# A change to a kernel

A Trainium2 kernel in Tile. Each change is traced through the code before it is run; then its result is given, and at the end why.

## The inputs

From the reference program:

~~~python
D_MODEL = 2048
BATCH = 1
SEQ = 512
DEPTH = 1
GRID_W = 64
CTX_LEN = 256
FOURIER_GROUPS = 4
FOURIER_GROUP_W = 128
FOURIER_W = FOURIER_GROUPS * FOURIER_GROUP_W
MLA_HEADS = 8
Q_RANK = 512
KV_RANK = 256
QK_NOPE = 128
QK_ROPE = 64
QK_HEAD = QK_NOPE + QK_ROPE
V_HEAD = 128
ROPE_THETA = 10000.0
AXIS_PAIRS = QK_ROPE // 4
Q_BLOCK = 128
CONV_W = 512
CONV_K = 3
N_BRANCH = 3
D_FF = ((8 * D_MODEL // 3 + 255) // 256) * 256
N_MOD = 6
RMS_EPS = 1e-6
OFF_F = 0
OFF_CQ = OFF_F + FOURIER_W
OFF_CKV = OFF_CQ + Q_RANK
OFF_KR = OFF_CKV + KV_RANK
OFF_CX = OFF_KR + QK_ROPE
OFF_CB = OFF_CX + CONV_W
OFF_CC = OFF_CB + CONV_W
OFF_G = OFF_CC + CONV_W
N_IN = OFF_G + N_BRANCH * D_MODEL
kernel_name = "hybrid_fourier_mla_shortconv_dit"
_first_inputs = setup_inputs
_narrow_inputs = setup_inputs
~~~

The reference program's inputs, by name, type and shape:

~~~text
x: float32 [1, 512, 2048]
c: float32 [1, 2048]
ctx: float32 [1, 256, 2048]
c_ctx: float32 [2048]
w_ada: float32 [1, 2048, 12288]
b_ada: float32 [1, 12288]
norm_mix: float32 [1, 2048]
norm_ffn: float32 [1, 2048]
w_in: float32 [1, 2048, 9024]
b_gate: float32 [1, 6144]
q_a_norm: float32 [1, 512]
kv_a_norm: float32 [1, 256]
w_uq: float32 [1, 512, 1536]
w_ukv: float32 [1, 256, 2048]
q_norm: float32 [1, 192]
k_norm: float32 [1, 192]
w_f_out: float32 [1, 512, 2048]
w_mla_out: float32 [1, 1024, 2048]
conv_w: float32 [1, 3, 512]
w_conv_out: float32 [1, 512, 2048]
w_out: float32 [1, 2048, 2048]
w_ffn_gate: float32 [1, 2048, 5632]
w_ffn_up: float32 [1, 2048, 5632]
w_ffn_down: float32 [1, 5632, 2048]
~~~

## The kernel

This version passes the check below. Parts that the changes do not touch are left out, as marked.

~~~python
import math
from contextlib import ExitStack
import concourse.bass as bass
import concourse.tile as tile
from concourse import mybir
from concourse.masks import make_identity
from concourse._compat import with_exitstack
F32 = mybir.dt.float32
F32R = mybir.dt.float32r
BF16 = mybir.dt.bfloat16
AF = mybir.ActivationFunctionType
ALU = mybir.AluOpType
AX = mybir.AxisListType
PS = bass.MemoryType.PSUM
DR = bass.MemoryType.DRAM
P = 128
T = 512
D = 2048
KT = D // P
NCTX = 256
DFF = 5632
H = 8
NOPE = 128
ROPE = 64
KEYS = T + NCTX
OFF_CQ, OFF_CKV, OFF_CX, OFF_CB, OFF_CC, OFF_G = 512, 1024, 1344, 1856, 2368, 2880
EPS = 1e-6
@with_exitstack
def hybrid_block(ctx: ExitStack, tc: tile.TileContext, I, out):
# ... lines 30 to 32 left out
    w_uq, w_ukv = I["w_uq"][0], I["w_ukv"][0]
    const = ctx.enter_context(tc.tile_pool(name="const", bufs=1))
    tmp = ctx.enter_context(tc.tile_pool(name="tmp", bufs=3))
    small = ctx.enter_context(tc.tile_pool(name="small", bufs=2))
    ypool = ctx.enter_context(tc.tile_pool(name="ypool", bufs=8))
    dram = ctx.enter_context(tc.tile_pool(name="dram", bufs=1, space=DR))
    padr = ctx.enter_context(tc.tile_pool(name="padr", bufs=1, side="right"))
    for pool, n in ((const, 56), (padr, 56)):
        pad = pool.tile([P, n], F32, name="pad")
        nc.gpsimd.memset(pad, 0.0)
    def t2(name="t2"):
        return tmp.tile([P, 512], F32, tag="t2", name=name)
    def yt(name, dt):
        return ypool.tile([P, 2, 512], dt, tag="yt", name=name)
    def tk(t):
        return slice(t * P, (t + 1) * P)
    def split_load(src, a, n):
        raw = stage.tile([P, a, n], F32, tag="raw", name="raw")
        nc.sync.dma_start(raw, src)
        hi = stage.tile([P, a, n], F32R, tag="whi", name="whi")
        lo = stage.tile([P, a, n], F32R, tag="wlo", name="wlo")
        nc.scalar.copy(hi, raw)
        nc.vector.tensor_tensor(lo, raw, hi.bitcast(F32), op=sub)
        return hi, lo
    def wblk(w, k0, nk, c0, n):
        return split_load(w[k0 * P:(k0 + nk) * P, c0:c0 + n].rearrange("(k p) n -> p k n", p=P), nk, n)
    def mm3(ps, a, b, start, stop):
        nc.tensor.matmul(ps, a[0], b[0], start=start, stop=False)
        nc.tensor.matmul(ps, a[1], b[0], start=False, stop=False)
        nc.tensor.matmul(ps, a[0], b[1], start=False, stop=stop)
    def split_to(hi, lo, src):
        nc.scalar.copy(hi, src)
        nc.vector.tensor_tensor(lo, src, hi.bitcast(F32), op=sub)
    ident = const.tile([P, P], F32, name="ident")
    make_identity(nc, ident)
    ones = const.tile([P, P], F32, name="ones")
    nc.vector.memset(ones, 1.0)
    mhalf = const.tile([P, 8], F32, name="mhalf")
    nc.vector.memset(mhalf, -0.5)
    cols = const.tile([P, P], F32, name="cols")
    cols2 = const.tile([P, P], F32, name="cols2")
    C_C, C_CC, C_NM, C_NF, C_BG, C_QA, C_KVA, C_QN, C_KN = 0, 16, 32, 48, 64, 112, 116, 118, 119
    C2_BA, C2_CW = 0, 96
    def rsq(dst, v):
        nc.gpsimd.tensor_tensor(dst, v, mhalf[:, :v.shape[-1]], op=ALU.pow)
    silc = const.tile([P, 32], F32, name="silc")
    modc = const.tile([P, 4, 16], F32, name="modc")
    a2 = const.tile([P, 16], F32, name="a2")
    AL = const.tile([P, KT, 2], F32, name="AL")
    SH = const.tile([P, KT, 2], F32, name="SH")
    gqk = const.tile([P, 1], F32, name="gqk")
    st_q = const.tile([P, 4], F32, name="st_q")
    rcq = const.tile([P, 4], F32, name="rcq")
    rcq2 = const.tile([P, 4], F32, name="rcq2")
    st_kv = const.tile([P, 6], F32, name="st_kv")
    rkv = const.tile([P, 6], F32, name="rkv")
    rkv2 = const.tile([P, 6], F32, name="rkv2")
    krss = const.tile([P, 6], F32, name="krss")
    krot = const.tile([P, 6, ROPE], F32, name="krot")
    spx = [dram.tile([P, 2, 512], F32, name=f"spx{i}") for i in range(8)]
    spa = [dram.tile([P, 512], F32, name=f"spa{i}") for i in range(KT)]
    spg = [dram.tile([P, 512], F32, name=f"spg{i}") for i in range(KT)]
    spn = [[dram.tile([P, 2, 512], F32, name=f"spn{c}_{i}") for i in range(8)] for c in range(3)]
    spf = [dram.tile([P, 4, 256], F32, name=f"spf{i}") for i in range(DFF // 256)]
    actx = ExitStack()
    actp = actx.enter_context(tc.tile_pool(name="act1", bufs=16, reuse_waits="tile"))
    stage = actx.enter_context(tc.tile_pool(name="stage1", bufs=3, reuse_waits="tile"))
    sx = ExitStack()
    spool = sx.enter_context(tc.tile_pool(name="spool", bufs=6, reuse_waits="tile"))
    rx = ExitStack()
    rawpool = rx.enter_context(tc.tile_pool(name="rawpool", bufs=5, side="right", reuse_waits="tile"))
    psx = ExitStack()
    psp = psx.enter_context(tc.tile_pool(name="ps0", bufs=5, space=PS, reuse_waits="tile"))
    def bank(tag, name, bufs):
        return psp.tile([P, 512], F32, tag=tag, name=name, bufs=bufs)
    def act(name, dt):
        return actp.tile([P, 2, 512], dt, tag="act", name=name)
    order = ExitStack()
    order.enter_context(tc.manual_schedule(engines={mybir.EngineType.SP}))
    xs = small.tile([P, 4, 2], F32, name="xs", bufs=1)
    xT = [yt(f"xT{i}", F32) for i in range(8)]
    def load_tok(src, nt, half, ss, poolf):
        r = []
        for t in range(nt):
            x = poolf()
            nc.sync.dma_start(x, src[t * P:(t + 1) * P, half * 1024:(half + 1) * 1024])
            r.append(x)
        tok_stats(r, half, ss)
        return r
    def tok_stats(r, half, ss):
        for t, x in enumerate(r):
            junk = tmp.tile([P, 1024], BF16, tag="junk", name="junk", bufs=1)
            nc.scalar.activation(junk, x, AF.Square, accum_out=ss[:, t, half:half + 1])
    xr_ = [load_tok(I["x"][0], 4, 0, xs, lambda: spool.tile([P, 1024], F32, tag="s", name="xtok")),
           load_tok(I["x"][0], 4, 1, xs, lambda: actp.tile([P, 1024], F32, tag="act", name="xtok"))]
    rows = t2("rows")
    rows2 = t2("rows2")
    def load_rows(dst, r0, ap, n):
        (nc.scalar if dst is rows else nc.gpsimd).dma_start(dst[r0:r0 + n, :P], ap)
# ... lines 132 to 142 left out
    def x_tr(half):
        r = xr_[half]
        for k in range(8):
            kt = half * 8 + k
            pt = bank("tp", "ptx", 2)
            for t in range(4):
                nc.tensor.transpose(pt[:, t * P:(t + 1) * P], r[t][:, k * P:(k + 1) * P], ident)
            if half == 0 or k % 2 == 0:
                nc.vector.tensor_copy(xT[kt // 2][:, kt % 2], pt)
            else:
                nc.scalar.copy(xT[kt // 2][:, kt % 2], pt)
# ... lines 154 to 162 left out
    cst = [actp.tile([P, 8, P], F32R, tag="act", name=f"cst{i}") for i in range(2)]
# ... lines 164 to 170 left out
    def bcast_rows(dst, rs, n):
        pt = bank("tp", "ptb", 2)
        for t in range(n):
            dg = small.tile([P, P], F32, tag="dg", name="dg", bufs=2)
            nc.vector.tensor_scalar(dg, ident, rs[:, t:t + 1], None, op0=mul)
            nc.tensor.matmul(pt[:, t * P:(t + 1) * P], ones, dg, start=True, stop=True)
        nc.vector.tensor_copy(dst, pt[:, :n * P])
    def row_rstd(ss, n, width):
        ms = small.tile([P, 8], F32, tag="ms", name="ms")
        nc.vector.tensor_tensor(ms[:, :n], ss[:, :, 0], ss[:, :, 1], op=add)
        nc.vector.tensor_scalar(ms[:, :n], ms[:, :n], 1.0 / width, EPS, op0=mul, op1=add)
        rs = small.tile([P, 8], F32, tag="rs", name="rs")
        rsq(rs[:, :n], ms[:, :n])
        return rs
    rbc = spool.tile([P, 512], F32, tag="rbc", name="rbc", bufs=1)
# ... lines 186 to 190 left out
    rbc_c = spool.tile([P, NCTX], F32, tag="rbcc", name="rbc_c", bufs=1)
    POOL_UNITS = (0, 2, 4)
    fps = [bank("ps", f"fps{t}", 5) for t in range(4)]
    fq = []
    def f_step(n=1):
        for _ in range(n):
            if fq:
                c, j, t, fw = fq.pop(0)
                mm3(fps[t], (hh[c][:, j, tk(t)], hl[c][:, j, tk(t)]), fw,
                    c == 0 and j == 0, c == 7 and j == 1)
    for c in range(8):
        gv = bank("gv", "gv", 1) if c % 2 else bank("ps", "gv", 5)
        late = []
        for k2 in range(8):
            if k2 % 2:
                raw = stage.tile([P, 2, 2, 256], F32, tag="raw", name="raws")
            else:
                raw = rawpool.tile([P, 2, 2, 256], F32, tag="raws", name="raws", bufs=4)
# ... lines 209 to 212 left out
            hi = stage.tile([P, 2, 512], F32R, tag="whi", name="whi")
            lo = stage.tile([P, 2, 512], F32R, tag="wlo", name="wlo")
# ... lines 215 to 233 left out
        gs = small.tile([P, 4, 2, 2], F32, tag="gs", name="gs")
        nc.vector.tensor_copy(gs.rearrange("p a b c -> p (a b c)"), pt[:, :16])
        g2 = small.tile([P, 4, 2], F32, tag="g2", name="g2")
# ... lines 237 to 252 left out
        rawf = stage.tile([P, 2, 512], F32, tag="raw", name="rawf")
        nc.sync.dma_start(rawf, w_in[2 * c * P:2 * (c + 1) * P, 0:512].rearrange("(k p) n -> p k n", p=P))
        for j in range(2):
            fhi = rawpool.tile([P, 512], F32R, tag="fhi", name="fhi", bufs=3)
            flo = rawpool.tile([P, 512], F32R, tag="flo", name="flo", bufs=3)
# ... lines 258 to 260 left out
    Fh = [spool.tile([P, 2, 512], F32R, tag="s", name=f"Fh{i}") for i in range(2)]
    Fl = [spool.tile([P, 2, 512], F32R, tag="s", name=f"Fl{i}") for i in range(2)]
    for t in range(4):
        split_to(Fh[t // 2][:, t % 2], Fl[t // 2][:, t % 2], fps[t])
    def hk(kt, sl=slice(None)):
        return hh[kt // 2][:, kt % 2, sl], hl[kt // 2][:, kt % 2, sl]
    mod_steps = []
    mod_acc = [None]
    def mod_step(b, kt):
        raw = rpool_m.tile([P, 1024], F32, tag="mraw", name="mraw")
        nc.sync.dma_start(raw, w_ada[kt * P:(kt + 1) * P, 2 * D + b * 1024:2 * D + (b + 1) * 1024])
        if kt == 0:
            mod_acc[0] = apool.tile([P, 1024], F32, tag="macc", name="macc", bufs=1)
# ... lines 274 to 276 left out
        if kt == KT - 1:
            acc = mod_acc[0]
            pt = bank("tp", "ptm", 2)
            hi = stage.tile([P, 2, 512], F32R, tag="whi", name="mhi")
            lo = stage.tile([P, 2, 512], F32R, tag="wlo", name="mlo")
# ... lines 282 to 290 left out
            m, k0 = b // 2, (b % 2) * 8
            nc.vector.tensor_tensor(modc[:, m, k0:k0 + 8].rearrange("p (i j) -> p j i", i=2),
                                    pc[:, :8].rearrange("p (j i) -> p j i", i=2),
                                    cols2[:, C2_BA + 32 + b * 8:C2_BA + 40 + b * 8].rearrange("p (i j) -> p j i", i=2), op=add)
    for b in range(8):
        for kt in range(KT):
            mod_steps.append((b, kt))
    def mods(n=1):
        for _ in range(n):
            if mod_steps:
                mod_step(*mod_steps.pop(0))
    rx.close()
    cqx = ExitStack()
    cqp = cqx.enter_context(tc.tile_pool(name="cqp", bufs=4, side="right", reuse_waits="tile"))
    cqr = [spool.tile([P, 2, 512], F32, tag="s", name=f"cqr{i}") for i in range(2)]
    ctok = [[None, None], [None, None]]
    cqps = [bank("ps", f"cqp{t}", 5) for t in range(4)]
    for k2 in range(8):
        w = wblk(w_in, 2 * k2, 2, OFF_CQ, 512)
        nc.sync.dma_start(spx[k2], xT[k2])
        if 2 <= k2 < 6:
            i, t = (k2 - 2) // 2, k2 % 2
            ctok[i][t] = ypool.tile([P, 1024], F32, tag="yt", name="ctok")
            nc.sync.dma_start(ctok[i][t], I["ctx"][0][tk(t), i * 1024:(i + 1) * 1024])
        for j in range(2):
            kt = 2 * k2 + j
            for t in range(4):
                mm3(cqps[t], hk(kt, tk(t)), (w[0][:, j], w[1][:, j]), kt == 0, kt == KT - 1)
    for t in range(4):
        junk = tmp.tile([P, 1024], BF16, tag="junk", name="junk", bufs=1)
# ... lines 321 to 325 left out
    cqT = [[cqp.tile([P, 512], F32R, tag="cq3", name=f"cqT{j}{s}", bufs=8) for s in range(2)] for j in range(4)]
    for j in range(4):
# ... lines 328 to 332 left out
        nc.vector.scalar_tensor_tensor(cqT[j][1], pt, g, cqT[j][0].bitcast(F32), op0=mul, op1=sub)
    order.close()
    cs = small.tile([P, 2, 2], F32, name="cs", bufs=1)
    for half in range(2):
        tok_stats(ctok[half], half, cs)
    bcast_rows(rbc_c, row_rstd(cs, 2, D), 2)
    for q in range(4):
        hch[q] = ypool.tile([P, 4, NCTX], F32R, tag="yt", name=f"hch{q}")
        hcl[q] = ypool.tile([P, 4, NCTX], F32R, tag="yt", name=f"hcl{q}")
# ... lines 342 to 356 left out
    for k2 in range(8):
        w = wblk(w_in, 2 * k2, 2, OFF_CKV, 320)
        for j in range(2):
            kt = 2 * k2 + j
            ww = (w[0][:, j], w[1][:, j])
            for t in range(6):
                lhs = hk(kt, tk(t)) if t < 4 else (hch[kt // 4][:, kt % 4, tk(t - 4)], hcl[kt // 4][:, kt % 4, tk(t - 4)])
                mm3(kvp[t][:, :320], lhs, ww, kt == 0, kt == KT - 1)
    kvr = [spool.tile([P, 3, 320], F32, tag="s", name=f"kvr{i}") for i in range(2)]
    for t in range(6):
        junk = tmp.tile([P, 1024], BF16, tag="junk", name="junk", bufs=1)
        nc.scalar.activation(junk[:, :256], kvp[t][:, :256], AF.Square, accum_out=st_kv[:, t:t + 1])
        nc.scalar.activation(junk[:, :64], kvp[t][:, 256:320], AF.Square, accum_out=krss[:, t:t + 1])
        nc.vector.tensor_copy(kvr[t // 3][:, t % 3], kvp[t][:, :320])
    psx.close()
    psx = ExitStack()
    psp = psx.enter_context(tc.tile_pool(name="ps1", bufs=6, space=PS, reuse_waits="tile"))
    gx = ExitStack()
    gpool = gx.enter_context(tc.tile_pool(name="gpool", bufs=8, side="right", reuse_waits="tile"))
    nc.vector.tensor_scalar(st_kv, st_kv, 1.0 / 256, EPS, op0=mul, op1=add)
# ... lines 377 to 379 left out
    def rope_tables(pool, gain, name):
        cs = t2("rcs")[:, :256].rearrange("p (t s f) -> p t s f", t=4, s=2)
        nc.sync.dma_start(cs, I["rope"].rearrange("(t p) (s f) -> p t s f", p=P, s=2))
        gb = const.tile([P, ROPE], F32, name="gb" + name)
        nc.sync.dma_start(gb, gain[0, NOPE:].partition_broadcast(P))
        C = pool.tile([P, 4, ROPE], F32, tag="C" + name, name="C" + name, bufs=1)
        S = pool.tile([P, 4, ROPE], F32, tag="S" + name, name="S" + name, bufs=1)
        g1 = gb[:, 0:32].unsqueeze(1).broadcast_to([P, 4, 32])
        g2 = gb[:, 32:64].unsqueeze(1).broadcast_to([P, 4, 32])
        nc.vector.tensor_tensor(C[:, :, :32], cs[:, :, 0], g1, op=mul)
        nc.vector.tensor_tensor(C[:, :, 32:], cs[:, :, 0], g2, op=mul)
        nc.vector.scalar_tensor_tensor(S[:, :, :32], cs[:, :, 1], -1.0, g2, op0=mul, op1=mul)
        nc.vector.tensor_tensor(S[:, :, 32:], cs[:, :, 1], g1, op=mul)
        return C, S, gb
    Ck, Sk, gk = rope_tables(gpool, I["k_norm"], "k")
    for t in range(6):
        kr = kvr[t // 3][:, t % 3, 256:320]
        if t < 4:
            a = small.tile([P, 2, ROPE], F32, tag="ra", name="ra")
            b = small.tile([P, 2, ROPE], F32, tag="rb", name="rb")
# ... lines 400 to 402 left out
            nc.vector.tensor_tensor(krot[:, t], a[:, 0], b[:, 0], op=add)
        else:
            nc.vector.tensor_tensor(krot[:, t], kr, gk, op=mul)
    ckvT = [[cqp.tile([P, KEYS], F32R, tag="cq2", name=f"ckvT{j}{s}", bufs=4) for s in range(2)] for j in range(2)]
# ... lines 407 to 416 left out
    TH = T // 2 + 2
    G = [ypool.tile([P, 2, 2, 272], F32R, tag="yt", name=f"G{g}")[:, :, :, :TH] for g in range(4)]
    for tr in range(2):
# ... lines 420 to 427 left out
        for g in range(4):
            split_to(G[g][:, 0, tr], G[g][:, 1, tr], gp[g][:, :TH])
    dc = split_load(I["dft_c"].rearrange("s p n -> p s n"), 2, P)
    fTh = [yt(f"fTh{i}", F32R) for i in range(2)]
    fTl = [yt(f"fTl{i}", F32R) for i in range(2)]
    for g in range(4):
# ... lines 434 to 441 left out
        nc.vector.tensor_tensor(f[:, 257:512], sa[:, 255:0:-1], pb[:, 255:0:-1], op=add)
        split_to(fTh[g // 2][:, g % 2], fTl[g // 2][:, g % 2], f)
    gx.close()
    sx.close()
    rmx = ExitStack()
    rpool_m = rmx.enter_context(tc.tile_pool(name="mraw", bufs=3, reuse_waits="tile"))
    kv0p = cqx.enter_context(tc.tile_pool(name="kv0p", bufs=2, side="right", reuse_waits="tile"))
    ax = ExitStack()
    apool = ax.enter_context(tc.tile_pool(name="apool", bufs=2, side="right", reuse_waits="tile"))
    sel = apool.tile([P, 2, P], F32R, tag="sel", bufs=1, name="sel")
    nc.gpsimd.memset(sel.bitcast(F32), 0.0)
    for i in range(2):
        nc.scalar.copy(sel[:, i, i:i + 1], ones[:, :1])
    def proj_pair(w, c0, nkt, rhs, name, side=0):
        pp = [bank("ps", name, 6) for _ in range(2)]
        for k0 in range(0, nkt, 4):
            ww = wblk(w, k0, 4, c0, 256)
            mods(side)
            for k in range(4):
                kt = k0 + k
                for n in range(2):
                    mm3(pp[n], (ww[0][:, k, tk(n)], ww[1][:, k, tk(n)]), rhs(kt), kt == 0, kt == nkt - 1)
        return pp
    vTh = [yt(f"vTh{i}", F32R) for i in range(2)]
    vTl = [yt(f"vTl{i}", F32R) for i in range(2)]
    for i in range(2):
# ... lines 468 to 470 left out
        for n in range(2):
            ct = 2 * i + n
            wv = [cols2[:, C2_CW + 4 * k + ct:C2_CW + 4 * k + ct + 1] for k in range(3)]
            uu = apool.tile([P, 512], F32, tag="cu", name="cu", bufs=2)
            yy = apool.tile([P, 512], F32, tag="cy", name="cy", bufs=2)
# ... lines 476 to 479 left out
            nc.vector.scalar_tensor_tensor(yy[:, :511], uu[:, 1:], wv[2], yy[:, :511], op0=mul, op1=add)
            ys.append(yy)
        cb = proj_pair(w_in, OFF_CB + 256 * i, KT, hk, "pcb", 1)
        for n in range(2):
            nc.vector.tensor_tensor(ys[n], ys[n], cb[n], op=mul)
            split_to(vTh[i][:, n], vTl[i][:, n], ys[n])
    def fk(kt):
        return fTh[kt // 2][:, kt % 2], fTl[kt // 2][:, kt % 2]
    def vk(kt):
        return vTh[kt // 2][:, kt % 2], vTl[kt // 2][:, kt % 2]
    def gate(b, j, n, pp):
        s = apool.tile([P, 512], F32, tag="sg", name="sg", bufs=4)
        nc.scalar.activation(s, pp, AF.Sigmoid, bias=cols[:, C_BG + b * 16 + 2 * j + n:C_BG + b * 16 + 2 * j + n + 1])
        return s
    for j in range(8):
        c0 = 256 * j
        g0 = proj_pair(w_in, OFF_G + c0, KT, hk, "pg0", 1)
        s0 = [gate(0, j, n, g0[n]) for n in range(2)]
        yf = proj_pair(I["w_f_out"][0], c0, 4, fk, "pyf", 1)
        for n in range(2):
            nc.vector.tensor_tensor(s0[n], s0[n], yf[n], op=mul)
        g2_ = proj_pair(w_in, OFF_G + 2 * D + c0, KT, hk, "pg2", 1)
        s2 = [gate(2, j, n, g2_[n]) for n in range(2)]
        yc = proj_pair(I["w_conv_out"][0], c0, 4, vk, "pyc")
        for n in range(2):
            nc.vector.tensor_tensor(s2[n], s2[n], yc[n], op=mul)
            nc.gpsimd.tensor_tensor(s0[n], s0[n], s2[n], op=add)
            nc.sync.dma_start(spa[2 * j + n], s0[n])
        g1 = proj_pair(w_in, OFF_G + D + c0, KT, hk, "pg1", 1)
        for n in range(2):
            s1 = gate(1, j, n, g1[n])
            nc.sync.dma_start(spg[2 * j + n], s1)
    mods(200)
    raw = stage.tile([P, 2, 512], F32, tag="raw", name="raw")
    nc.sync.dma_start(raw, w_ukv[:, :512].rearrange("(k p) n -> p k n", p=P))
    kv0 = [kv0p.tile([P, 2, 512], F32R, tag="kv0", name=f"kv0{s}", bufs=2) for s in range(2)]
    split_to(kv0[0], kv0[1], raw)
    ax.close()
    rmx.close()
    actx.close()
    psx.close()
    bx = ExitStack()
    bpool = bx.enter_context(tc.tile_pool(name="bpool", bufs=4, reuse_waits="tile"))
    stage = bx.enter_context(tc.tile_pool(name="stageb", bufs=2, reuse_waits="tile"))
    rpool = bx.enter_context(tc.tile_pool(name="rpool", bufs=2, side="right", reuse_waits="tile"))
    psx = ExitStack()
    psp = psx.enter_context(tc.tile_pool(name="ps2", bufs=2, space=PS, reuse_waits="tile"))
    Cq, Sq, _ = rope_tables(rpool, I["q_norm"], "q")
    heads, attn = {}, []
    def prep(hp):
        kT = [bpool.tile([P, 4, KEYS], F32R, tag="kT", name=f"kT{s}") for s in range(2)]
        vv = [[bpool.tile([P, 3, 2, P], F32R, tag="vh", name=f"vh{u}"),
               kv0p.tile([P, 3, 2, P], F32R, tag="kv0", name=f"vl{u}", bufs=2) if hp == H // 2 - 1
               else ypool.tile([P, 3, 2, P], F32R, tag="yt", name=f"vl{u}")] for u in range(2)]
        qT = [bpool.tile([P, 4 - 2 * s, 512], F32R, tag=f"qT{s}", name=f"qT{s}", bufs=2) for s in range(2)]
        sq = small.tile([P, 4, 2], F32, tag="sq", name="sq")
        qsc = small.tile([P, 4, 2], F32, tag="qsc", name="qsc")
        heads[hp] = (qT, kT, vv, qsc)
        W = {}
        def kv_mm(t):
            if t == 0:
                W["kv"] = kv0 if hp == 0 else wblk(w_ukv, 0, 2, hp * 512, 512)
            kvw = W["kv"]
            if hp == 0 and t % 2:
                ps = psp.tile([P, 2, 512], F32, tag="sc", name="kvps", bufs=2)[:, 0]
            else:
                ps = bank("mm", "kvps", 2)
            for kt in range(2):
                mm3(ps, (ckvT[kt][0][:, tk(t)], ckvT[kt][1][:, tk(t)]), (kvw[0][:, kt], kvw[1][:, kt]), kt == 0, kt == 1)
            p3 = ps.rearrange("p (h s d) -> p h s d", h=2, s=2)
            ss = small.tile([P, 2], F32, tag="kss", name="kss")
            junk = tmp.tile([P, 1024], BF16, tag="junk", name="junk", bufs=1)
            for h in range(2):
                nc.scalar.activation(junk[:, :P], p3[:, h, 0], AF.Square, accum_out=ss[:, h:h + 1])
            nc.gpsimd.tensor_scalar(ss, ss, rkv2[:, t:t + 1], krss[:, t:t + 1], op0=mul, op1=add)
            rk = small.tile([P, 2], F32, tag="rk", name="rk")
            rsq(rk, ss)
            vh, vl = vv[t // 3][0][:, t % 3], vv[t // 3][1][:, t % 3]
            nc.scalar.activation(vh, p3[:, :, 1], AF.Copy, scale=rkv[:, t:t + 1])
            nc.vector.scalar_tensor_tensor(vl, p3[:, :, 1], rkv[:, t:t + 1], vh.bitcast(F32), op0=mul, op1=sub)
            kn = small.tile([P, 2], F32, tag="kn", name="kn")
            nc.gpsimd.tensor_scalar(kn, rk, rkv[:, t:t + 1], None, op0=mul)
            ks = t2("ks")
            for h in range(2):
                nc.scalar.activation(ks[:, tk(h)], p3[:, h, 0], AF.Copy, scale=kn[:, h:h + 1])
                nc.gpsimd.tensor_scalar(ks[:, 256 + P * h:256 + P * h + P].rearrange("p (u d) -> p u d", u=2),
                                        krot[:, t].unsqueeze(1).broadcast_to([P, 2, ROPE]), rk[:, h:h + 1], None, op0=mul)
            return ks
        def kv_tr(t, ks):
            pt = bank("tp", "ptk", 2)
            for i in range(4):
                nc.tensor.transpose(pt[:, tk(i)], ks[:, tk(i)], ident)
            pn = pt[:, :256].rearrange("p (a b) -> p a b", a=2)
            kh, kl = kT[0][:, :2, tk(t)], kT[1][:, :2, tk(t)]
            nc.scalar.activation(kh, pn, AF.Copy, scale=gqk)
            nc.vector.scalar_tensor_tensor(kl, pn, gqk, kh.bitcast(F32), op0=mul, op1=sub)
            split_to(kT[0][:, 2:, tk(t)], kT[1][:, 2:, tk(t)], pt[:, 256:].rearrange("p (a b) -> p a b", a=2))
        def q_mm(t):
            if t == 0:
                W["q"] = [wblk(w_uq, 2 * i, 2, hp * 384, 384) for i in range(2)]
            if hp == 0 and t % 2:
                ps = psp.tile([P, 2, 512], F32, tag="sc", name="qps", bufs=2)[:, 0]
            else:
                ps = bank("mm", "qps", 2)
            for kt in range(4):
                w = W["q"][kt // 2]
                mm3(ps[:, :384], (cqT[kt][0][:, tk(t)], cqT[kt][1][:, tk(t)]), (w[0][:, kt % 2], w[1][:, kt % 2]), kt == 0, kt == 3)
            p3 = ps[:, :384].rearrange("p (h d) -> p h d", h=2)
            junk = tmp.tile([P, 1024], BF16, tag="junk", name="junk", bufs=1)
            for h in range(2):
                nc.scalar.activation(junk[:, :192], p3[:, h], AF.Square, accum_out=sq[:, t, h:h + 1])
            qs = t2("qs")
            nc.scalar.copy(qs[:, :256].rearrange("p (h d) -> p h d", h=2), p3[:, :, :NOPE])
            ra = small.tile([P, 2, ROPE], F32, tag="ra", name="ra")
            rb = small.tile([P, 2, ROPE], F32, tag="rb", name="rb")
            x1, x2 = p3[:, :, 128:160], p3[:, :, 160:192]
            nc.vector.tensor_tensor(ra, p3[:, :, 128:192], Cq[:, t].unsqueeze(1).broadcast_to([P, 2, ROPE]), op=mul)
            nc.vector.tensor_tensor(rb[:, :, :32], x2, Sq[:, t, :32].unsqueeze(1).broadcast_to([P, 2, 32]), op=mul)
            nc.vector.tensor_tensor(rb[:, :, 32:], x1, Sq[:, t, 32:].unsqueeze(1).broadcast_to([P, 2, 32]), op=mul)
            nc.vector.tensor_tensor(qs[:, 256:].rearrange("p (h u d) -> p h u d", h=2, u=2),
                                    ra.unsqueeze(2).broadcast_to([P, 2, 2, ROPE]),
                                    rb.unsqueeze(2).broadcast_to([P, 2, 2, ROPE]), op=add)
            return qs
        def q_tr(t, qs):
            pt = bank("tp", "ptq", 2)
            for i in range(4):
                nc.tensor.transpose(pt[:, tk(i)], qs[:, tk(i)], ident)
            p4 = pt.rearrange("p (a b) -> p a b", a=4)
            nc.scalar.copy(qT[0][:, :, tk(t)], p4)
            nc.vector.tensor_tensor(qT[1][:, :, tk(t)], p4[:, :2], qT[0][:, :2, tk(t)].bitcast(F32), op=sub)
            nc.vector.tensor_tensor(qT[0][64:, 2:, tk(t)], p4[64:, 2:], qT[0][64:, 2:, tk(t)].bitcast(F32), op=sub)
            if t == 3:
                for u in range(4):
                    nc.vector.tensor_scalar(sq[:, u], sq[:, u], rcq2[:, u:u + 1], EPS, op0=mul, op1=add)
                rsq(qsc.rearrange("p a b -> p (a b)"), sq.rearrange("p a b -> p (a b)"))
                for u in range(4):
                    nc.vector.tensor_scalar(qsc[:, u], qsc[:, u], rcq[:, u:u + 1], 192.0 ** -0.5, op0=mul, op1=mul)
        prev = None
        for mmf, trf, n in ((kv_mm, kv_tr, 6), (q_mm, q_tr, 4)):
            for t in range(n):
                r = mmf(t)
                if prev is not None:
                    prev[0](*prev[1:])
                prev = (trf, t, r)
                yield
        prev[0](*prev[1:])
        yield
    def scores(i):
        hp, h, qt = i // 8, i // 4 % 2, i % 4
        qT, kT, vv, qsc = heads[hp]
        sc = psp.tile([P, 2, 512], F32, tag="sc", name="sc", bufs=2)
        for half in range(2):
            ksl = slice(384 * half, 384 * half + 384)
            o = sc[:, half, :384]
            mm3(o, (qT[0][:, h, tk(qt)], qT[1][:, h, tk(qt)]), (kT[0][:, h, ksl], kT[1][:, h, ksl]), True, False)
            for s in range(2):
                nc.tensor.matmul(o, qT[0][:, 2 + h, tk(qt)], kT[s][:, 2 + h, ksl], start=False, stop=s == 1)
        s3 = sc[:, :, :384]
        mx = small.tile([P, 1], F32, tag="mx", name="mx")
        nc.vector.reduce_max(mx, s3, axis=AX.XY)
        nb = small.tile([P, 1], F32, tag="nb", name="nb")
        nc.vector.tensor_scalar(nb, mx, qsc[:, qt, h:h + 1], -1.0, op0=mul, op1=mul)
        pr = rpool.tile([P, 2, 384], F32, tag="pr", name="pr")
        sm = small.tile([P, 1], F32, tag="sm", name="sm")
        nc.scalar.activation(pr, s3, AF.Exp, bias=nb, scale=qsc[:, qt, h:h + 1], accum_out=sm)
        ri = small.tile([P, 1], F32, tag="ri", name="ri")
        nc.vector.reciprocal(ri, sm)
        nc.vector.tensor_scalar(pr, pr, ri, None, op0=mul)
        return pr
    def transp(i, pr, PT):
        for half in range(2):
            pt = bank("tp", "ptp", 2)
            for b in range(3):
                nc.tensor.transpose(pt[:, tk(b)], pr[:, half, tk(b)], ident)
            p3t = pt[:, :384].rearrange("p (a b) -> p a b", a=3)
            split_to(PT[half][0][:, :, tk(i % 2)], PT[half][1][:, :, tk(i % 2)], p3t)
    def weigh(i, PT):
        hp, h, qp = i // 8, i // 4 % 2, i % 4 // 2
        vv = heads[hp][2]
        if hp == len(attn):
            attn.append((yt(f"ath{hp}", F32R), yt(f"atl{hp}", F32R)))
        av = bank("mm", "avps", 2)
        for kt in range(6):
            v = vv[kt // 3]
            mm3(av[:, :256], (v[0][:, kt % 3, h], v[1][:, kt % 3, h]), (PT[kt // 3][0][:, kt % 3], PT[kt // 3][1][:, kt % 3]),
                kt == 0, kt == 5)
        o = slice(256 * qp, 256 * qp + 256)
        split_to(attn[hp][0][:, h, o], attn[hp][1][:, h, o], av[:, :256])
    for _ in prep(0):
        pass
    NI = 4 * H
    nxt = iter(())
    PTs = {}
    prs = {0: scores(0)}
    for i in range(NI):
        if i % 8 == 0 and i // 8 + 1 < H // 2:
            nxt = prep(i // 8 + 1)
        if i % 2 == 0:
            PTs[i // 2] = [[rpool.tile([P, 3, 256], F32R, tag=f"PT{s}", name=f"PT{s}", bufs=3) for s in range(2)]
                           for _ in range(2)]
        if i + 1 < NI:
            prs[i + 1] = scores(i + 1)
        if i % 2 == 0 and i > 0:
            weigh(i - 1, PTs.pop(i // 2 - 1))
        transp(i, prs.pop(i), PTs[i // 2])
        next(nxt, None)
        if i % 8 in (1,3,5,6):
            next(nxt, None)
    weigh(NI - 1, PTs.pop(NI // 2 - 1))
    psx.close()
    bx.close()
    cqx.close()
    act2x = ExitStack()
    actp = act2x.enter_context(tc.tile_pool(name="act2", bufs=16, reuse_waits="tile"))
    stage = act2x.enter_context(tc.tile_pool(name="stage2", bufs=3, reuse_waits="tile"))
    ex = ExitStack()
    ep = ex.enter_context(tc.tile_pool(name="ep1", bufs=2, side="right", reuse_waits="tile"))
    psx = ExitStack()
    psp = psx.enter_context(tc.tile_pool(name="ps3", bufs=6, space=PS, reuse_waits="tile"))
    def ak(kt):
        return attn[kt // 2][0][:, kt % 2], attn[kt // 2][1][:, kt % 2]
    mh, ml = [], []
    for j in range(8):
        mh.append(act(f"mh{j}", F32R))
        ml.append(act(f"ml{j}", F32R))
        ld = []
        for n in range(2):
            g = ep.tile([P, 512], F32, tag="lg", name="lg", bufs=4)
            a = ep.tile([P, 512], F32, tag="la", name="la", bufs=4)
            nc.sync.dma_start(g, spg[2 * j + n])
            nc.sync.dma_start(a, spa[2 * j + n])
            ld.append((g, a))
        ym = proj_pair(I["w_mla_out"][0], 256 * j, 8, ak, "pym")
        for n in range(2):
            g, a = ld[n]
            nc.vector.tensor_tensor(g, g, ym[n], op=mul)
            nc.gpsimd.tensor_tensor(a, a, g, op=add)
            split_to(mh[j][:, n], ml[j][:, n], a)
    def mk(kt):
        return mh[kt // 2][:, kt % 2], ml[kt // 2][:, kt % 2]
    ex.close()
    MS = (0, 3, 2, 5, 4, 6, 1)
    FO = (0, 2, 6, 4, 3, 1, 5)
    wg, wu, wd = I["w_ffn_gate"][0], I["w_ffn_up"][0], I["w_ffn_down"][0]
    NP = DFF // 256
    CH = ((0, 8), (8, 8), (16, 6))
    wx = ExitStack()
    wpool = wx.enter_context(tc.tile_pool(name="wforms", bufs=3, side="right", reuse_waits="tile"))
    raws, forms = {}, {}
    seq = [[("u" if w else "g", j, "h", (wg, wu)[w], 0, 8) for w in (0, 1)] for j in range(NP)]
    seq = [seq[0]] + [[b] for p in seq[1:] for b in p]
    for q, (p0, n_p) in enumerate(CH):
        seq += [[(q, j, q, wd, 2 * p0, n_p)] for j in range(8)]
    G = []
    for bs in seq:
        G += [(b, c) for c in range(bs[0][5] // 2) for b in bs]
    PL = 12
    def is_plain(i):
        return i < PL or G[i][0][0] not in ("g", "u")
    def load_w(i):
        if i < len(G):
            (_, j, _, w, r0, _), c = G[i]
            r0 = (r0 + 4 * c) * P
            raws[i] = wpool.tile([P, 2, 4, P], F32, tag="raw", name="raw", bufs=2)
            nc.sync.dma_start(raws[i].rearrange("p u (b q) n -> p (u b) (q n)", b=2),
                              w[r0:r0 + 4 * P, 256 * j:256 * j + 256].rearrange("(k p) n -> p k n", p=P))
    def form_w(i):
        if i < len(G):
            r = raws.pop(i)
            hi = wpool.tile([P, 2, 7, P], F32R, tag="fhi", name="whi")
            lo = wpool.tile([P, 2, 7, P], F32R, tag="flo", name="wlo")
            forms[i] = (hi, lo)
            if is_plain(i):
                split_to(hi[:, :, 0:4], lo[:, :, 0:4], r)
                return
            f = wpool.tile([P, 2, 4, P], F32, tag="wsum", name="wsum", bufs=2)
            nc.gpsimd.tensor_tensor(f[:, :, 0:2], r[:, :, 1:3], r[:, :, 3:4].broadcast_to([P, 2, 2, P]), op=add)
            nc.gpsimd.tensor_tensor(f[:, :, 2], f[:, :, 0], r[:, :, 2], op=add)
            nc.gpsimd.tensor_tensor(f[:, :, 3], f[:, :, 2], r[:, :, 0], op=add)
            split_to(hi[:, :, 0:3], lo[:, :, 0:3], r[:, :, 0:3])
            split_to(hi[:, :, 3:7], lo[:, :, 3:7], f)
    ex = ExitStack()
    ep = ex.enter_context(tc.tile_pool(name="ep2", bufs=2, side="right", reuse_waits="tile"))
    xa = [None] * 8
    sqa = ep.tile([P, 512], F32, tag="sqa", name="sqa", bufs=1)
    nc.vector.scalar_tensor_tensor(a2, modc[:, 2], 1.0, cols[:, C_NF:C_NF + 16], op0=add, op1=mul)
    pms = bank("tp", "pms", 2)
    def mk(kt):
        return mh[kt // 2][:, kt % 2], ml[kt // 2][:, kt % 2]
    def sumsq(s, start, stop):
        for t in range(4):
            nc.tensor.matmul(pms[:, t:t + 1], s[:, tk(t)], ones[:, :1], start=start and t == 0, stop=stop and t == 3)
    order = ExitStack()
    for j in range(8):
        xr = ep.tile([P, 2, 512], F32, tag="xr", name="xr", bufs=1)
        nc.sync.dma_start(xr, spx[j])
        if j == 7:
            sumsq(sqa, True, False)
        po = proj_pair(I["w_out"][0], 256 * j, KT, mk, "pwo")
        xn = ep.tile([P, 2, 512], F32, tag="xn", name="xn", bufs=1)
        xa[j] = yt(f"xa{j}", F32)
        if j == 7:
            order.enter_context(tc.manual_schedule())
            load_w(3)
            load_w(4)
        for n in range(2):
            kt = 2 * j + n
            nc.vector.scalar_tensor_tensor(xn[:, n], po[n], modc[:, 0, kt:kt + 1], xr[:, n], op0=mul, op1=add)
            if kt == 0:
                nc.scalar.activation(sqa, xn[:, n], AF.Square)
            else:
                s = t2("sq2")
                nc.scalar.activation(s, xn[:, n], AF.Square)
                if j < 7:
                    nc.gpsimd.tensor_tensor(sqa, sqa, s, op=add)
                else:
                    sumsq(s, False, n == 1)
        for n in range(2):
            nc.scalar.activation(xa[j][:, n], xn[:, n], AF.Copy, scale=a2[:, 2 * j + n:2 * j + n + 1])
        nc.sync.dma_start(spn[0][j], xn)
        if j in (3, 4, 5):
            load_w(j - 3)
            form_w(j - 3)
    ms = small.tile([P, 8], F32, tag="ms", name="ms")
    nc.vector.tensor_scalar(ms[:, :4], pms[:, :4], 1.0 / D, EPS, op0=mul, op1=add)
    rs = small.tile([P, 8], F32, tag="rs", name="rs")
    rsq(rs[:, :4], ms[:, :4])
    rb2 = bank("tp", "ptb", 2)
    for t in range(4):
        dg = ep.tile([P, P], F32, tag="dg2", name="dg2", bufs=4)
        nc.vector.tensor_scalar(dg, ident, rs[:, t:t + 1], None, op0=mul)
        nc.tensor.matmul(rb2[:, tk(t)], ones, dg, start=True, stop=True)
    rbs = tmp.tile([P, 512], F32, tag="junk", name="rbs", bufs=1)
    def norm(c, rb):
        h = xa[c]
        if c == 0:
            for j in range(2):
                nc.vector.tensor_tensor(h[:, j], h[:, j], rb, op=mul)
        else:
            nc.vector.tensor_tensor(h, h, rb.unsqueeze(1).broadcast_to([P, 2, 512]), op=mul)
        for j in range(2):
            nc.scalar.activation(h[:, j], h[:, j], AF.Identity, bias=modc[:, 1, 2 * c + j:2 * c + j + 1])
    norm(0, rb2)
    nc.scalar.copy(rbs, rb2)
    ex.close()
    psx.close()
    act2x.close()
    mx_ = ExitStack()
    mpool = mx_.enter_context(tc.tile_pool(name="mpool", bufs=8, reuse_waits="tile"))
    psx = ExitStack()
    psp = psx.enter_context(tc.tile_pool(name="ps4", bufs=2, space=PS, reuse_waits="tile"))
    mv, arr = {}, {}
    def load_a(q, p):
        arr[q, p] = yt("araw", F32).rearrange("p a (b n) -> p (a b) n", b=2)
        nc.sync.dma_start(arr[q, p], spf[CH[q][0] + p])
    def form_a(q, p):
        m = mv[q, p] = mpool.tile([P, 2, 7, 256], F32R, tag="mv", name=f"mv{p}")
        split_to(m[:, 0, 0:4], m[:, 1, 0:4], arr.pop((q, p)))
    def form_h(p):
        b = xa[p].rearrange("p k (h t) -> p (k h) t", h=2)
        m = mv["h", p] = mpool.tile([P, 2, 7, 256], F32R, tag="mv", name=f"mv{p}")
        if p == 0:
            for j in range(2):
                split_to(m[:, 0, 2 * j:2 * j + 2], m[:, 1, 2 * j:2 * j + 2], b[:, 2 * j:2 * j + 2])
        else:
            split_to(m[:, 0, 0:4], m[:, 1, 0:4], b)
        if p < 6:
            norm(p + 2, rbs)
    def form_hs(p):
        b = xa[p].rearrange("p k (h t) -> p (k h) t", h=2)
        m = mv["h", p]
        ta = t2("ta").rearrange("p (a n) -> p a n", a=2)
        tb = t2("tb")[:, :256]
        nc.gpsimd.tensor_tensor(ta, b[:, 3:4].broadcast_to([P, 2, 256]), b[:, 1:3], op=sub)
        nc.vector.tensor_tensor(tb, b[:, 1], ta[:, 1], op=sub)
        nc.vector.tensor_tensor(b[:, 0], b[:, 0], tb, op=sub)
        split_to(m[:, 0, 4:6], m[:, 1, 4:6], ta)
        split_to(m[:, 0, 6], m[:, 1, 6], tb)
    def form_h0(p):
        b = xa[p].rearrange("p k (h t) -> p (k h) t", h=2)
        split_to(mv["h", p][:, 0, 3], mv["h", p][:, 1, 3], b[:, 0])
    def plain(sp, hi, lo, q, c, n_p):
        for u in range(2):
            m = mv[q, 2 * c + u]
            for k in range(2):
                for n in range(2):
                    w = 2 * k + n
                    mm3(sp[:, 2 * n:2 * n + 2].rearrange("p a n -> p (a n)"), (hi[:, u, w], lo[:, u, w]),
                        [m[:, x, 2 * k:2 * k + 2].rearrange("p a n -> p (a n)") for x in range(2)],
                        c + u + k == 0, 2 * c + u + 1 == n_p and k == 1)
    def products(sp, hi, lo, q, c, n_p):
        for u in range(2):
            m = mv[q, 2 * c + u]
            first, last = c + u == 0, 2 * c + u == n_p - 1
            for f in FO:
                o = sp[:, f]
                nc.tensor.matmul(o, hi[:, u, f], m[:, 0, MS[f]], start=first and f % 2 == 0, stop=False, skip_group_check=True)
                nc.tensor.matmul(o, lo[:, u, f], m[:, 0, MS[f]], start=False, stop=False, skip_group_check=True)
                nc.tensor.matmul(o, hi[:, u, f], m[:, 1, MS[f]], start=False, stop=last, skip_group_check=True)
    def recombine(sp, out):
        wk = yt("wk", F32).rearrange("p a (b n) -> p (a b) n", b=2)
        nc.scalar.copy(wk[:, 0], sp[:, 2])
        nc.vector.tensor_tensor(wk[:, 1], sp[:, 5], wk[:, 0], op=sub)
        nc.vector.tensor_tensor(wk[:, 2:4], sp[:, 3:5], wk[:, 1:2].broadcast_to([P, 2, 256]), op=add)
        nc.vector.tensor_tensor(out[:, 0], sp[:, 0], wk[:, 0], op=add)
        nc.vector.tensor_tensor(out[:, 1], sp[:, 6], wk[:, 2], op=sub)
        nc.vector.tensor_tensor(out[:, 2], sp[:, 1], wk[:, 3], op=add)
        nc.vector.tensor_tensor(out[:, 3], sp[:, 4], wk[:, 2], op=add)
    halves = {}
    def load_x(kind, j):
        xds[j] = yt("xd", F32)
        nc.sync.dma_start(xds[j], spn[kind][j])
    def close_block(kind, j, sp, last):
        pl = sp[:, 0:4]
        if kind in ("g", "u"):
            if kind == "u" and j == 0:
                o = pl
            elif kind == "g" and j == 0:
                o = wpool.tile([P, 2, 4, P], F32, tag="wsum", name="fo", bufs=2).rearrange("p u q n -> p (u q n)") \
                    .rearrange("p (a n) -> p a n", a=4)
                nc.scalar.activation(o, pl, AF.Silu)
            else:
                o = yt("fo", F32).rearrange("p a (b n) -> p (a b) n", b=2)
                if (kind, j) == ("g", 1):
                    nc.scalar.activation(o, pl, AF.Silu)
                else:
                    recombine(sp, o)
                    yield
                    if kind == "g":
                        nc.scalar.activation(o, o, AF.Silu)
            if kind == "g":
                halves[j] = o
            else:
                g = halves.pop(j)
                (nc.gpsimd if j else nc.vector).tensor_tensor(g, g, o, op=mul)
                nc.sync.dma_start(spf[j], g)
            return
        xd = xds.pop(j)
        po = pl.rearrange("p (a b) n -> p a (b n)", b=2)
# ... lines 919 to 938 left out
    def at(i, *w):
        beside.setdefault(i, []).append(w)
# ... lines 941 to 955 left out
    for i, (b, c) in enumerate(G):
# ... lines 957 to 964 left out
        if c == 0:
            sps[b[:2]] = psp.tile([P, 8, 256], F32, tag="sp", name="pf" + {"g": "g", "u": "u"}.get(b[0], "d"))
# ... lines 967 to 976 left out
        for _ in x:
# ... lines 978 to 982 left out
_INS = ["x", "c", "ctx", "c_ctx", "w_ada", "b_ada", "norm_mix", "norm_ffn", "w_in", "b_gate", "q_a_norm", "kv_a_norm",
        "w_uq", "w_ukv", "q_norm", "k_norm", "w_f_out", "w_mla_out", "conv_w", "w_conv_out", "w_out",
        "w_ffn_gate", "w_ffn_up", "w_ffn_down"]
def _tables():
    import numpy as np
    t = np.arange(T)
    inv = (np.float32(10000.0) ** (-np.arange(16, dtype=np.float32) / np.float32(16))).astype(np.float32)
    ang = np.concatenate([(t // 64)[:, None].astype(np.float32) * inv, (t % 64)[:, None].astype(np.float32) * inv], axis=1)
    rope = np.concatenate([np.cos(ang), np.sin(ang)], axis=1).astype(np.float32)
    a = 2 * np.pi * ((t[:, None] * np.arange(T // 2 + 2)[None]) % T) / T
    dft_t = np.stack([np.cos(a), np.sin(a)]).astype(np.float32)
    n = np.arange(P)
    b = 2 * np.pi * ((n[:, None] * n[None]) % P) / P
    dft_c = (np.stack([np.cos(b), np.sin(b)]) / math.sqrt(T * P)).astype(np.float32)
    return {"rope": rope, "dft_t": dft_t, "dft_c": dft_c}
def kernel(**inputs):
# ... lines 999 to 1007 left out
    for name, v in given.items():
        a = _np.ascontiguousarray(v)
        arrays[f"in_{name}_dram"] = a
        aps[name] = nc.dram_tensor(f"in_{name}_dram", a.shape, _mybir.dt.from_np(a.dtype), kind="ExternalInput").ap()
    o = nc.dram_tensor("out_0_dram", (T, D), _mybir.dt.from_np(_np.dtype("float32")), kind="ExternalOutput").ap()
# ... lines 1013 to 1017 left out
~~~

## The check

Each version is built for the chip and then run in the instruction-level simulator with its race detector on. The run must end, and the outputs must be finite and agree with the reference within bounds. A version can fail by a data race, a semaphore race, a deadlock, NaN or inf, wrong values, a read of memory that it has not written, or a refusal by the build. The simulator fills memory that was never written with NaN and refuses most reads of bytes that still belong to an earlier tile. Tile gives a tile its slot at its first write; tiles of one tag take their slots in the order in which the code first writes them, while other ready work may be reordered; a deadlock over slots is found when the kernel is built.

## Change 1, to the kernel above

~~~diff
--- before.py
+++ after.py
@@ -537,8 +537,6 @@
         heads[hp] = (qT, kT, vv, qsc)
         W = {}
         def kv_mm(t):
-            if t == 0:
-                W["kv"] = kv0 if hp == 0 else wblk(w_ukv, 0, 2, hp * 512, 512)
             kvw = W["kv"]
             if hp == 0 and t % 2:
                 ps = psp.tile([P, 2, 512], F32, tag="sc", name="kvps", bufs=2)[:, 0]
@@ -559,6 +557,8 @@
             nc.vector.scalar_tensor_tensor(vl, p3[:, :, 1], rkv[:, t:t + 1], vh.bitcast(F32), op0=mul, op1=sub)
             kn = small.tile([P, 2], F32, tag="kn", name="kn")
             nc.gpsimd.tensor_scalar(kn, rk, rkv[:, t:t + 1], None, op0=mul)
+            return t, p3, rk, kn
+        def kv_scale(t, p3, rk, kn):
             ks = t2("ks")
             for h in range(2):
                 nc.scalar.activation(ks[:, tk(h)], p3[:, h, 0], AF.Copy, scale=kn[:, h:h + 1])
@@ -575,8 +575,6 @@
             nc.vector.scalar_tensor_tensor(kl, pn, gqk, kh.bitcast(F32), op0=mul, op1=sub)
             split_to(kT[0][:, 2:, tk(t)], kT[1][:, 2:, tk(t)], pt[:, 256:].rearrange("p (a b) -> p a b", a=2))
         def q_mm(t):
-            if t == 0:
-                W["q"] = [wblk(w_uq, 2 * i, 2, hp * 384, 384) for i in range(2)]
             if hp == 0 and t % 2:
                 ps = psp.tile([P, 2, 512], F32, tag="sc", name="qps", bufs=2)[:, 0]
             else:
@@ -614,15 +612,48 @@
                 rsq(qsc.rearrange("p a b -> p (a b)"), sq.rearrange("p a b -> p (a b)"))
                 for u in range(4):
                     nc.vector.tensor_scalar(qsc[:, u], qsc[:, u], rcq[:, u:u + 1], 192.0 ** -0.5, op0=mul, op1=mul)
+        def raw_load(w, k0, c0, n):
+            raw = stage.tile([P, 2, n], F32, tag="raw", name="raw")
+            nc.sync.dma_start(raw, w[k0 * P:(k0 + 2) * P, c0:c0 + n].rearrange("(k p) n -> p k n", p=P))
+            return raw
+        def split_raw(raw, n):
+            hi = stage.tile([P, 2, n], F32R, tag="whi", name="whi")
+            lo = stage.tile([P, 2, n], F32R, tag="wlo", name="wlo")
+            split_to(hi, lo, raw)
+            return hi, lo
+        R = {} if hp == 0 else {"kv": raw_load(w_ukv, 0, hp * 512, 512)}
+        R[0] = raw_load(w_uq, 0, hp * 384, 384)
+        yield
+        W["kv"] = kv0 if hp == 0 else split_raw(R["kv"], 512)
+        yield
         prev = None
-        for mmf, trf, n in ((kv_mm, kv_tr, 6), (q_mm, q_tr, 4)):
-            for t in range(n):
-                r = mmf(t)
-                if prev is not None:
-                    prev[0](*prev[1:])
-                prev = (trf, t, r)
-                yield
-        prev[0](*prev[1:])
+        for t in range(6):
+            if prev is not None:
+                ks = kv_scale(*prev)
+            yield
+            new = kv_mm(t)
+            if prev is not None:
+                kv_tr(t - 1, ks)
+            prev = new
+            if t == 4:
+                W["q"] = [split_raw(R[0], 384)]
+            if t == 5:
+                R[1] = raw_load(w_uq, 2, hp * 384, 384)
+            yield
+        for t in range(4):
+            if t == 0:
+                ks = kv_scale(*prev)
+                W["q"].append(split_raw(R[1], 384))
+            yield
+            new = q_mm(t)
+            if t == 0:
+                kv_tr(5, ks)
+            else:
+                q_tr(t - 1, prev)
+            prev = new
+            yield
+        yield
+        q_tr(3, prev)
         yield
     def scores(i):
         hp, h, qt = i // 8, i // 4 % 2, i % 4
@@ -642,6 +673,8 @@
         pr = rpool.tile([P, 2, 384], F32, tag="pr", name="pr")
         sm = small.tile([P, 1], F32, tag="sm", name="sm")
         nc.scalar.activation(pr, s3, AF.Exp, bias=nb, scale=qsc[:, qt, h:h + 1], accum_out=sm)
+        return pr, sm
+    def divide(pr, sm):
         ri = small.tile([P, 1], F32, tag="ri", name="ri")
         nc.vector.reciprocal(ri, sm)
         nc.vector.tensor_scalar(pr, pr, ri, None, op0=mul)
@@ -670,22 +703,26 @@
     NI = 4 * H
     nxt = iter(())
     PTs = {}
-    prs = {0: scores(0)}
+    order = ExitStack()
+    order.enter_context(tc.manual_schedule())
+    prs = {0: divide(*scores(0))}
     for i in range(NI):
         if i % 8 == 0 and i // 8 + 1 < H // 2:
             nxt = prep(i // 8 + 1)
         if i % 2 == 0:
             PTs[i // 2] = [[rpool.tile([P, 3, 256], F32R, tag=f"PT{s}", name=f"PT{s}", bufs=3) for s in range(2)]
                            for _ in range(2)]
-        if i + 1 < NI:
-            prs[i + 1] = scores(i + 1)
+        ahead = scores(i + 1) if i + 1 < NI else None
         if i % 2 == 0 and i > 0:
             weigh(i - 1, PTs.pop(i // 2 - 1))
+        next(nxt, None)
         transp(i, prs.pop(i), PTs[i // 2])
-        next(nxt, None)
-        if i % 8 in (1,3,5,6):
+        for _ in range(3 if i % 8 in (1, 3, 5, 6) else 1):
             next(nxt, None)
+        if ahead:
+            prs[i + 1] = divide(*ahead)
     weigh(NI - 1, PTs.pop(NI // 2 - 1))
+    order.close()
     psx.close()
     bx.close()
     cqx.close()
~~~

### Trace

1. The diff, hunk by hunk.
 - `kv_mm`, `q_mm`: the weight loads at `t == 0` go away; `W["kv"]` and `W["q"]` must now be filled elsewhere.
 - `kv_mm` is cut in two: it returns `t, p3, rk, kn`, and the new `kv_scale` makes `ks` (tag `t2`) from PSUM `p3`, `rk`, `kn`.
 - New `raw_load`, `split_raw` on stage tags `raw`, `whi`, `wlo`; the prep driver is rewritten with many more `yield`s.
 - `scores` stops after the Exp and returns `pr, sm`; `divide` does the reciprocal and the scaling.
 - Main loop: `manual_schedule()` around it, `scores(i + 1)` first, then `weigh`, one `next`, `transp`, one or three `next`s, then `divide`.

2. Weights, new names. `W["kv"]` is set in the second segment of prep, ahead of `kv_mm(0)`. `W["q"]` gets its first element after `kv_mm(4)` and its second in the first q segment, both ahead of `q_mm(0)`, which indexes `W["q"][kt // 2]` with kt up to 3. `R[1]` is loaded after `kv_mm(5)` and split one segment later. Row ranges 0..255 and 256..511 of `w_uq` match the old `2 * i` blocks. Every name is written before use.

3. Can stage slots jam? `stageb` has `bufs=2`. Tag `raw` for hp >= 1: kv, R[0], R[1]; the third needs kv's slot, which the kv split freed long before. Tag `whi`: kv, q0, q1; the third split comes after `kv_mm(5)`, kv's last reader. At most two are live, so program order can always be served.

4. PSUM in the split `kv_mm`. `p3` is a view of a `mm` bank (bufs 2) and now lives until `kv_scale`. Between them `weigh` may take the other `mm` bank and finishes with it by `split_to`. The driver calls `kv_scale(*prev)` before `kv_mm(t)`, so slot A is read out before its next taking two allocations later. For hp 0 odd t uses `sc`, again with the scale preceding further takings. `kn` and `rk` have two slots, with one new pair per `kv_mm`. The `activation` and the GpSimd `tensor_scalar` in `kv_scale` are unchanged; GpSimd reads only SBUF, `krot` and `rk`, legal since the Trainium skill says it has no PSUM access.

5. `scores`/`divide`. `pr` has two slots: `pr(i)` awaits `transp(i)` while `pr(i+1)` is being written. `sm` likewise has two. `divide(*ahead)` comes before `transp(i+1)` in the following trip. This holds.

6. `PT` tags: `bufs=3`, two tiles per pair. The even-trip `weigh(i - 1)` is emitted before `transp(i)` writes the new pair, so the old two are free. `kT` and `vh` of hp+2 land in slots of hp; `weigh(7)` at i = 8 comes before the first `next` there, and `scores(7)` ran at i = 6. These close.

7. The count of segments in prep. The yields are: 1 after the raw loads, 2 after the kv split; the kv loop gives two per t, so 3..14; the q loop gives two per t, so 15..22; then a bare `yield` is 23; `q_tr(3, prev)` followed by `yield` is 24. Call n runs the code up to yield n. Thus `kv_tr(5)` runs in call 16, `q_tr(0)` in call 18, `q_tr(2)` in call 22, call 23 does nothing, and `q_tr(3)` runs in call 24.

8. The count of calls. Each trip makes 1 + 1, or 1 + 3 when i % 8 is in (1, 3, 5, 6). Running totals after i = 0..7: 2, 6, 8, 12, 14, 18, 22, 24. The total fits exactly, so the generator is finished by the end of trip 7.

9. Is everything that head pair 1 needs ready when `scores(8)` is emitted? That call stands at the top of trip i = 7, before trip 7's two `next` calls, so only 22 calls have been made. For i = 8: hp = 1, h = 0, qt = 0. It reads `qT[0][:, 0, tk(0)]`, written in call 18, and the h = 0 part of `kT` over all keys, last written in call 16. Those are in time.

10. It also reads `qsc`: `nc.vector.tensor_scalar(nb, mx, qsc[:, qt, h:h + 1], ...)` and the Exp with `scale=qsc[:, qt, h:h + 1]`. Both lines remained in `scores`, not in `divide`. The only writers of `qsc` are in `q_tr` under `if t == 3`: `rsq(qsc..., sq...)` and the following multiplications. That is call 24, after `transp(7)` in trip 7, later in the program than `scores(8)`.

11. Could the old order have had the same shape? The old prep had 11 yields, and before trip 7 it had made 7 + 4 = 11 calls, so the last `q_tr` was already emitted. The new driver needs 24, with 22 made. The margin is lost, by two calls.

12. Could the dependency tracking rescue it? Tile derives dependencies from the traced order of accesses, so a read traced ahead of the write gets no wait on it; `manual_schedule` is entered as well. `qsc` of hp = 1 is a fresh tile of tag `qsc` (bufs 2), unwritten at that point; hp 0's tile is a different object. Nothing else writes it. The same happens at i = 15 and i = 23, where the slot's bytes last belonged to another head pair. Head pair 0 is safe: `for _ in prep(0)` runs to the end before `scores(0)`.

13. Weighing. Loads, slots and PSUM lifetimes close; step 10 does not, and it holds on every schedule, since the read precedes its only writer in the program. The expected first failure is a read of the `qsc` tile of head pair 1 before any write to it. NaN on the way, or a refusal at build of a tile without a slot, are less likely labels for the same fault.

Verdict before the run: it reads memory that it has not written, or goes out of bounds (chance of passing: 4 in 100).

### Result

The version read memory that it had not written, or went out of bounds.

~~~text
RuntimeError: Attempt to read data for sbuf tensor qsc_8097 (id: 1230) accessed memory that's uninitialized
~~~

## Trying a fix

Steps 8 to 10 found it: `qsc_8097` is head pair 1's `qsc`, read by `scores(8)` after 22 calls and written in call 24. `sq` is complete once `q_mm(3)` has run in call 22, so the block that fills `qsc` can stand there.

~~~diff
--- before.py
+++ after.py
@@ -598,4 +598,10 @@
                                     ra.unsqueeze(2).broadcast_to([P, 2, 2, ROPE]),
                                     rb.unsqueeze(2).broadcast_to([P, 2, 2, ROPE]), op=add)
+            if t == 3:
+                for u in range(4):
+                    nc.vector.tensor_scalar(sq[:, u], sq[:, u], rcq2[:, u:u + 1], EPS, op0=mul, op1=add)
+                rsq(qsc.rearrange("p a b -> p (a b)"), sq.rearrange("p a b -> p (a b)"))
+                for u in range(4):
+                    nc.vector.tensor_scalar(qsc[:, u], qsc[:, u], rcq[:, u:u + 1], 192.0 ** -0.5, op0=mul, op1=mul)
             return qs
         def q_tr(t, qs):
@@ -607,10 +613,4 @@
             nc.vector.tensor_tensor(qT[1][:, :, tk(t)], p4[:, :2], qT[0][:, :2, tk(t)].bitcast(F32), op=sub)
             nc.vector.tensor_tensor(qT[0][64:, 2:, tk(t)], p4[64:, 2:], qT[0][64:, 2:, tk(t)].bitcast(F32), op=sub)
-            if t == 3:
-                for u in range(4):
-                    nc.vector.tensor_scalar(sq[:, u], sq[:, u], rcq2[:, u:u + 1], EPS, op0=mul, op1=add)
-                rsq(qsc.rearrange("p a b -> p (a b)"), sq.rearrange("p a b -> p (a b)"))
-                for u in range(4):
-                    nc.vector.tensor_scalar(qsc[:, u], qsc[:, u], rcq[:, u:u + 1], 192.0 ** -0.5, op0=mul, op1=mul)
         def raw_load(w, k0, c0, n):
             raw = stage.tile([P, 2, n], F32, tag="raw", name="raw")
~~~

Call 22 ends trip 6, so `qsc` precedes `scores(8)`, and likewise `scores(16)` and `scores(24)`. `q_tr(3)` stays in call 24; its columns of `qT` are first read by `scores(11)` in trip 10. No tile is added, and `qsc` has two slots whose old readers are done. The remaining risk is a fault in the manually ordered loop that the early stop hid; the counted slots of `mm`, `t2`, `raw` and `whi` close. Chance of passing: 87 in 100.

The patched version passed the check.

The passing run confirms that `qsc` filled at the end of `q_mm(3)` is written before `scores(8)`, `scores(16)` and `scores(24)` read it, and that the early stop hid no further fault of the check; the patched version was not run on a chip. The patch cures the fault. Every `yield` and call of the change stays. It gives up only placement: the `qsc` block is now traced ahead of `q_tr(2)`. No other printed place needs mending.

## Why change 1 failed

The rule is one of tracing order: Tile makes a read wait only for a write already traced, so a read traced before its tile's only writer gets no wait on that writer. Before the change these lines were protected because all eleven calls of `prep` were made before trip 7.

A chip would be harmed (not run): by the code's order, bias and scale would come from whatever bytes lie there.

The trace in hindsight. Steps 7 to 10 decided it: 24 calls needed, 22 made, and both `qsc` reads left in `scores` rather than `divide`. Recounted, the totals 2, 6, 8, 12, 14, 18, 22, 24, the old eleven and the shortfall of two all hold. The result settles step 13's doubt between a build refusal, NaN and an unwritten read: the version built, and the simulator stopped at the read. Step 12's further places, i = 15 and i = 23, were not reached in that run; in the patched version call 22 fills `qsc` in trips 14 and 22, ahead of both. No deciding step rested on left-out lines.

To carry over. When a generator interleaved with a loop gains or loses `yield`s, or when its calls, its writes or their first consumers move, recount the calls made before the first consumer of each of its outputs is traced, and compare that with the call in which the output is written.
